# A change to a kernel

A Trainium2 kernel in raw Bass. Each change is traced through the code before it is run; then its result is given, and at the end why.

## The inputs

From the reference program:

~~~python
D_MODEL = 2048
BATCH = 1
SEQ = 256
DEPTH = 1
MIX_WIDTH = D_MODEL
ATT_HEADS = 8
ATT_HEAD_DIM = (MIX_WIDTH // 2) // ATT_HEADS
ATT_WIDTH = ATT_HEADS * ATT_HEAD_DIM
DILATED_CONFIGS = ((128, 1), (512, 4), (2048, 16))
RET_HEADS = 8
RET_V_DIM = (MIX_WIDTH - ATT_WIDTH) // RET_HEADS
RET_K_DIM = RET_V_DIM // 2
RET_QK_WIDTH = RET_HEADS * RET_K_DIM
RET_WIDTH = RET_HEADS * RET_V_DIM
RET_CHUNK = 128
IN_WIDTHS = (ATT_WIDTH, ATT_WIDTH, ATT_WIDTH, RET_QK_WIDTH, RET_QK_WIDTH, RET_WIDTH, RET_WIDTH)
IN_WIDTH = sum(IN_WIDTHS)
IN_SPLITS = tuple(int(i) for i in np.cumsum(IN_WIDTHS)[:-1])
D_FF = ((8 * D_MODEL // 3 + 255) // 256) * 256
N_ADA = 9
EPS = 1e-6
kernel_name = 'hybrid_dilated_attn_retention_macaron_adaln'
_drawn_inputs = setup_inputs
def setup_inputs(seed: int = 0) -> dict:
    key = jax.random.key(seed)
    ks = jax.random.split(key, 16)
    D = D_MODEL
    f32 = jnp.float32
    def nrm(k, shape, scale):
        return jax.random.normal(k, shape, f32) * scale
    def gain(k):
        return 1.0 + 0.01 * jax.random.normal(k, (DEPTH, D), f32)
    return {
        'x': jax.random.normal(ks[0], (BATCH, SEQ, D), f32),
        'c': jax.random.normal(ks[1], (BATCH, D), f32),
        'w_ada': nrm(ks[2], (DEPTH, D, N_ADA * D), 0.5 * D ** -0.5),
        'b_ada': nrm(ks[3], (DEPTH, N_ADA * D), 0.01),
        'g_ffn1': gain(ks[4]),
        'w1_gate': nrm(ks[5], (DEPTH, D, D_FF), D ** -0.5),
        'w1_up': nrm(ks[6], (DEPTH, D, D_FF), D ** -0.5),
        'w1_down': nrm(ks[7], (DEPTH, D_FF, D), D_FF ** -0.5),
        'g_mix': gain(ks[8]),
        'w_in': nrm(ks[9], (DEPTH, D, IN_WIDTH), D ** -0.5),
        'w_out': nrm(ks[10], (DEPTH, MIX_WIDTH, D), MIX_WIDTH ** -0.5),
        'g_ffn2': gain(ks[11]),
        'w2_gate': nrm(ks[12], (DEPTH, D, D_FF), D ** -0.5),
        'w2_up': nrm(ks[13], (DEPTH, D, D_FF), D ** -0.5),
        'w2_down': nrm(ks[14], (DEPTH, D_FF, D), D_FF ** -0.5),
        'g_final': 1.0 + 0.01 * jax.random.normal(ks[15], (D,), f32),
    }
def setup_inputs(seed=0):
    import zlib
    import numpy as np
    out = dict(_drawn_inputs(seed))
    spreads = {}
    factors = {'b_ada': 5.944, 'g_ffn1': 8.0, 'g_mix': 8.0, 'g_ffn2': 8.0, 'g_final': 5.49}
    for name, (base, spread) in spreads.items():
        noise = np.random.default_rng([zlib.crc32(name.encode()), seed]).standard_normal(out[name].shape)
        drawn = base * np.exp(spread * noise) if base else spread * noise
        out[name] = __import__('jax').numpy.asarray(drawn.astype(out[name].dtype))
    for name, factor in factors.items():
        out[name] = (out[name] * factor).astype(out[name].dtype)
    return out
~~~

## The kernel

This version passes the check below. Parts that the changes do not touch are left out, as marked.

~~~python
from contextlib import ExitStack
import numpy as np
import concourse.bass as bass
import concourse.mybir as mybir
F32 = mybir.dt.float32
F32R = mybir.dt.float32r
BF16 = mybir.dt.bfloat16
ALU = mybir.AluOpType
ACT = mybir.ActivationFunctionType
AX = mybir.AxisListType
P = 128
T = 256
D = 2048
DT = D // P
FF = 5632
GW = 512
NT = GW // P
KC = 2
CH = KC * GW
RING = 4
HEADS = 8
DK = 64
MIX_IN = 6144
EPS = 1e-6
ATT_SCALE = 128 ** -0.5
RET_SCALE = DK ** -0.5
NEG = -1.0e30
BODIES = FF // GW
FA = 6
EARLY = 4
LATE = 2
SLICES = DT // KC
SET = 4
GATES = (2, 5, 8)
AQ, AK, AV, RQ, RK, RV, RG = 0, 8, 16, 24, 28, 32, 40
class Group:
    def __init__(self, kind, n, side, chunks, ahead=None, tile0=0, column=0, parted=0, early_side=None):
        self.kind, self.n, self.side, self.chunks, self.count = kind, n, side, list(chunks), len(chunks)
        self.first, self.last = self.chunks[0], self.chunks[-1]
        self.ahead, self.tile0, self.column = ahead, tile0, column
        self.parted, self.early_side = parted, early_side
GATE, UP, DOWN, IN, OUT = "gate", "up", "down", "in", "out"
def early_steps():
    sets = [(8, 9, 10, 11), (4, 5, 6, 7), (0, 1, 2, 3)]
    order = [(0, 0, 0), (0, 1, 0), (1, 0, 0), (0, 1, 1), (1, 1, 0), (1, 0, 1), (1, 1, 1), (1, 0, 2), (1, 1, 2),
             (2, 0, 0), (2, 0, 1), (2, 0, 2), (1, 1, 3), (2, 0, 3), (1, 1, 4), (2, 1, 0), (2, 1, 1), (2, 1, 2), (2, 1, 3)]
    order += [(2, half, s) for s in range(4, SLICES) for half in range(2)]
    return [(g, s) for n, half, s in order for g in sets[n][2 * half:2 * half + 2]]
STEPS = early_steps()
# ... lines 50 to 52 left out
    def add(kind, side, count, first, tile0=0, column=0, early=(), early_side=None):
        g = Group(kind, numbers[kind], side, [*early, *range(first, first + count)], held.get(side), tile0, column,
                  len(early), early_side)
        numbers[kind] += 1
        held[side] = g
        groups.append(g)
# ... lines 59 to 90 left out
GROUPS, MARKS = plan()
WHOLE, PARTED, LATER = GROUPS[:SET], GROUPS[SET:3 * SET], GROUPS[SET:]
ASIDE = sorted(PARTED, key=lambda g: g.chunks[g.parted - 1])
OPEN_END = len(STEPS)
OPEN_W = OPEN_END - 4
CHUNKS = MARKS["end"]
NORM_AT = {1: MARKS["in"] - 1, 2: MARKS["ffn2"] - 1, 3: CHUNKS - 1}
TAIL = 4
QUARTERS = ((0, 0), (0, 1), (1, 0), (1, 1), (0, 2), (1, 2), (0, 3), (1, 3))
UNITS = ((0, 0, 2), (0, 2, 2), (0, 4, 4), (1, 0, 2), (1, 2, 2), (1, 4, 4), (0, 8, 4), (1, 8, 4), (0, 12, 4), (1, 12, 4))
NU = len(UNITS)
FREED = {q: max(i for i, (t, k, _) in enumerate(UNITS) if QUARTERS.index((t, k // 4)) == q - 4) + 1 for q in range(4, 8)}
HEADS_FROM = MARKS["in"] + 35
ROT_AT = (MARKS["in"] + 57, MARKS["in"] + 65)
RET_FROM = MARKS["in"] + 71
ADA_ORDER = ([16 * v + k for s in range(SLICES) for v in (1, 0) for k in (2 * s, 2 * s + 1)]
             + [16 * v + k for v in (2, 4, 3, 5, 7, 6, 8) for k in range(DT)])
ADA_PACE = ((OPEN_W + 2, 0), (MARKS["in"] - 8, 82), (MARKS["in"] + 6, 82), (MARKS["in"] + 33, 91),
            (MARKS["out"], 91), (MARKS["out"] + 20, 96), (MARKS["ffn2"] + 10, 96), (MARKS["ffn2"] + 78, 112))
def ada_chunks():
    at = []
    for (c0, n0), (c1, n1) in zip(ADA_PACE, ADA_PACE[1:]):
        at += [c0 + (c1 - c0) * (i + 1) // (n1 - n0) - 1 for i in range(n1 - n0)]
    return at
ADA_AT = ada_chunks()
ADA_EARLY = SLICES * 4
LOW_UNTIL = PARTED[5].last - 8
ADA_LOW = sum(at <= LOW_UNTIL for at in ADA_AT)
def vector_done(v):
    return ADA_AT[max(i for i, m in enumerate(ADA_ORDER) if m // DT == v) - ADA_EARLY]
def schedule():
    table = {}
    def put(chunk, *stages):
        table.setdefault(chunk, []).extend(stages)
# ... lines 125 to 129 left out
        def units(name, *numbers):
            return [(name, (n, u)) for u in numbers]
# ... lines 132 to 149 left out
    for g in GROUPS:
        e = g.last
        if g.kind == GATE:
            put(e, ("silu", g.n))
        elif g.kind == UP:
            put(e, ("product", g.n))
            turn = e + 2 if g not in WHOLE else OPEN_END + 2 * g.n
            put(turn, ("turn_hid", g.n))
            put(turn + 1, ("hid_lo", g.n))
        elif g.kind == IN:
            put(e, ("in_keep", g.n))
        else:
            n = next((n for n, c in NORM_AT.items() if c - 4 * g.count < e <= c), None)
            if e not in NORM_AT.values():
                put(e, ("residual", res))
                if n is not None:
                    put(e, ("squares", 4 * n + g.column))
                    if n == 3:
                        put(e + 2, ("final_gain", g.column))
                    if g.column == 2:
                        put(e + 2, ("partial", n))
            else:
                boundary(n, res)
            res += 1
    for i, g in enumerate(PARTED):
        put(g.ahead.last + (0 if g.kind == GATE else 2), ("restore", i))
    h0 = HEADS_FROM
    for h in range(HEADS):
        put(h0 + 3 * h, ("turn_qk", h))
        put(h0 + 3 * h + 1, ("scores", h), ("mask", h))
        put(h0 + 3 * h + 2, ("exp", h))
        put(h0 + 3 * h + 3, ("probs", h))
        put(h0 + 3 * h + 4, ("turn_p", h))
        put(h0 + 3 * h + 5, ("attend", h), ("split_att", h))
    for i, c in enumerate(ROT_AT):
        put(c, ("rotate", i))
    for j in range(4):
        put(ROT_AT[1] + 2 + j, ("turn_qk", HEADS + j))
    for h in range(HEADS):
        put(RET_FROM + 2 * h, ("ret_scores", h))
        put(RET_FROM + 2 * h + 1, ("ret_out", h))
        put(RET_FROM + 2 * h + 2, ("stats", h))
    put(RET_FROM + 9, ("std", 0))
    for h in range(4):
        put(RET_FROM + 11 + h, ("norm_o", h))
    put(RET_FROM + 17, ("std", 1), ("silu_g", 0))
    for p in range(2):
        put(RET_FROM + 18 + p, ("gated", 2 * p), ("gated", 2 * p + 1))
        put(RET_FROM + 19 + p, ("turn_y", p))
        put(RET_FROM + 20 + p, ("split_ret", p))
    for h in range(4, 8):
        put(RET_FROM + 17 + h // 2, ("norm_o", h))
    for p in range(2, 4):
        put(RET_FROM + 25, *([("silu_g", 1)] if p == 2 else []), ("gated", 2 * p), ("gated", 2 * p + 1))
        put(RET_FROM + 25 + p, ("turn_y", p))
        put(RET_FROM + 25 + p, ("split_ret", p))
    return table
SCHEDULE = schedule()
def ring():
    extra = {NORM_AT[n] + 1 + i: RING + i for n in (1, 2) for i in range(2)}
    slot, before, user, turn = [], [], {}, 0
    for c in range(CHUNKS):
        if c in extra:
            at = extra[c]
        else:
            at, turn = turn % RING, turn + 1
        slot.append(at)
        before.append(user.get(at))
        user[at] = c
    return slot, before
SLOT, BEFORE = ring()
def opening():
    order = [("ada", 0), ("ada", 1), ("inverse", 0), ("ada", 2), ("ada", 3), ("scale", 0), ("w", 0), ("low", 0)]
# ... lines 223 to 237 left out
OPENING = opening()
def ada_done(c):
    return ADA_EARLY + sum(at <= c for at in ADA_AT)
TABLE = [("ident", P), ("eps", 2), ("cos", T), ("sin", T), ("mask", 3 * P), ("count", 3 * P), ("decay", HEADS * T)]
EARLY_COLS = sum(n for _, n in TABLE[:2])
def tables():
    i = np.arange(P)
    part = {"ident": np.eye(P), "eps": np.full((P, 2), EPS)}
    angle = np.repeat(np.float32(1.0) / (np.float32(10000.0) ** np.linspace(0, 1, DK // 2, dtype=np.float32)), 2)
    at = np.arange(T, dtype=np.float32).reshape(2, P).T[:, :, None]
    theta = (at * angle[i % DK][None, None, :]).astype(np.float32).astype(np.float64)
    sign = np.where(i % 2 == 0, -1.0, 1.0)
    part["cos"], part["sin"] = np.cos(theta).reshape(P, T), (np.sin(theta) * sign).reshape(P, T)
# ... lines 251 to 254 left out
    far = np.arange(T)[None, :] - i[:, None]
    log_g = np.log(1.0 - 2.0 ** (-5.0 - np.arange(HEADS)))
    part["decay"] = np.concatenate(
        [np.where(far >= 0, np.exp(np.maximum(far, 0) * lg) * RET_SCALE, 0.0) for lg in log_g], 1)
    return np.concatenate([part[n] for n, _ in TABLE], 1).astype(np.float32)
def build(nc, x_in, c_in, w_ada, b_ada, gains_in, g_final, w_all, table_in_hbm, out_t):
    with ExitStack() as ctx:
        def sb(name, shape, dt=F32):
            return ctx.enter_context(nc.sbuf_tensor(name, shape, dt))
        def sem(name):
            return ctx.enter_context(nc.semaphore(name))
        gate_hbm = nc.dram_tensor("gate_rows", (3, D), F32).ap()
        HID_BYTES = FA * NT * 2 * T * 4
# ... lines 268 to 274 left out
        raw = sb("w_raw", [P, RING, CH])
        s0 = sb("scratch0", [P, 2 * GW])
        s1 = sb("scratch1", [P, 2 * GW])
        s2 = sb("scratch2", [P, 2 * GW])
        s3 = sb("scratch3", [P, 2 * GW])
        tab = sb("table", [P, table_in_hbm.shape[1]])
        ada = sb("ada", [P, 9 * DT])
# ... lines 282 to 292 left out
        rinv = sb("inverse_root", [P, 2])
        var = sb("var", [P, 3, 2 * HEADS])
        mv = sb("mean_var", [P, 2 * HEADS, 2])
        stats = sb("stats", [P, 2, 6])
        mx = sb("score_max", [P, 2, 2])
        nmx = sb("neg_max", [P, 2, 2])
# ... lines 299 to 305 left out
        hid = nc.alloc_sbuf_tensor_at("hidden", [P, FA * NT, 2 * T], F32R, offset=low)
        proj = nc.alloc_sbuf_tensor_at("projections", [P, MIX_IN // P, T], F32, offset=low)
        proj_r = nc.alloc_sbuf_tensor_at("projections_split", [P, MIX_IN // P, T], F32R, offset=low)
        ada_early = nc.alloc_sbuf_tensor_at("ada_early", [P, EARLY, D], F32, offset=low)
        xnt = nc.alloc_sbuf_tensor_at("x_turned", [P, DT, T], F32, offset=low + EARLY * D * 4)
        ada_low = nc.alloc_sbuf_tensor_at("ada_raw_low", [P, LATE, D], F32, offset=low + EARLY * D * 4)
        ps = ctx.enter_context(nc.psum_tensor("banks", [P, 8, 512], F32))
# ... lines 313 to 317 left out
        mask, count = tb["mask"], tb["count"]
        junk = s0[:, :].bitcast(BF16)
        c_in_sem = sem("c_in")
        ident_in = sem("ident_in")
# ... lines 322 to 330 left out
        early_in = [sem(f"early_in{i}") for i in range(EARLY)]
        ada_in = [sem(f"ada_in{i}") for i in range(LATE)]
        c_ready = sem("c_ready")
        hi_ready = sem("hi_ready")
        lo_ready = sem("lo_ready")
        w_free = sem("w_free")
        ada_step = sem("ada_step")
        gate_ready = sem("gate_ready")
        gate_out = sem("gate_out")
        gate_in = sem("gate_in")
        silu_ready = sem("silu_ready")
        hid_f32 = sem("hid_f32")
        hid_turned = sem("hid_turned")
        hid_hi = sem("hid_hi")
        hid_ready = sem("hid_ready")
        in_kept = sem("in_kept")
        res_free = sem("res_free")
        res_step = sem("res_step")
        sq_ready = sem("sq_ready")
        part_ready = sem("part_ready")
        rinv_ready = sem("rinv_ready")
        half_done = sem("half_done")
        mod_hi = sem("mod_hi")
        gained = sem("gained")
        root_ready = sem("root_ready")
        scl_ready = sem("scl_ready")
        xn_ready = sem("xn_ready")
        xt_done = sem("xt_done")
        xt_kept = sem("xt_kept")
        mod_f32 = sem("mod_f32")
        mod_ready = sem("mod_ready")
        dve_step = sem("dve_step")
        qk_turned = sem("qk_turned")
        qk_kept = sem("qk_kept")
        g_silu = sem("g_silu")
        rot_kept = sem("rot_kept")
        ra_done = sem("ra_done")
        ra_kept = sem("ra_kept")
        ro_done = sem("ro_done")
        ro_kept = sem("ro_kept")
        var_ready = sem("var_ready")
        std_ready = sem("std_ready")
        y_ret = sem("y_ret")
        y_turned = sem("y_turned")
        y_hi = sem("y_hi")
        y_ready = sem("y_ready")
        sc_done = sem("sc_done")
        sc_masked = sem("sc_masked")
        max_ready = sem("max_ready")
        exp_ready = sem("exp_ready")
        p_ready = sem("p_ready")
        pt_done = sem("pt_done")
        pt_kept = sem("pt_kept")
        ao_done = sem("ao_done")
        out_act = sem("out_act")
        out_dve = sem("out_dve")
        out_stored = sem("out_stored")
        block = ctx.enter_context(nc.Block())
        def hid_tiles(b):
            n = b % BODIES
            first = NT * (n if n < FA else n - FA)
            return slice(first, first + NT)
        def hid_buf(b):
            return (s1, s2)[b % 2]
        def by_tile(bank, n):
            return ps[:, bank:bank + (n + 1) // 2, :].rearrange("p b (n t) -> p (b n) t", t=T)
        def aside(i):
            at = i % 2 * 2 * GW
            if i < 4:
                return araw[:, i // 2, at:at + 2 * GW]
            if i < 6:
                return gate_row[:, at:at + 2 * GW]
            return tab[:, EARLY_COLS + at:EARLY_COLS + at + 2 * GW]
        def group(kind, n):
            return next(g for g in GROUPS if g.kind == kind and g.n == n)
        def both(buf):
            return buf.rearrange("p (b n) -> p b n", b=2)
        def scaled(q):
            return (s1, s2)[q % 2]
        def w_parts(c):
            at = SLOT[c]
            return (whi[:, at, :], wlo[:, at, :]) if at < RING else (whx[:, at - RING, :], wlx[:, at - RING, :])
        def unit_count(m):
            return SLICES + NU * (m[0] - 1) + m[1] + 1
        def xn_buf(t, q):
            return scaled(q)[:, t * GW:t * GW + GW]
        def xn_count(n, t, q):
            return 4 + 8 * (n - 1) + QUARTERS.index((t, q)) + 1
        def turned(u):
            t, k, count = UNITS[u]
            return ps[:, 4 + QUARTERS.index((t, k // 4)) % 4, k % 4 * P:(k % 4 + count) * P]
        def plain_unit(u):
            t, k, count = UNITS[u]
            at = 512 * (QUARTERS.index((t, k // 4)) % 2) + k % 4 * P
            return s3[:, at:at + count * P]
        def last_before(n, u):
            quarter = QUARTERS.index((UNITS[u][0], UNITS[u][1] // 4)) - 2
            if quarter < 0:
                return SLICES + NU * (n - 1)
            return SLICES + NU * (n - 1) + max(i for i, (t, k, _) in enumerate(UNITS) if QUARTERS.index((t, k // 4)) == quarter) + 1
        def plain(j):
            return s3[:, 512 * (j % 2):512 * (j % 2) + 512]
        def y_split(k):
            hi, lo = (AQ + k, AK + k) if k < HEADS else (RV + k - HEADS, RG + k - HEADS)
            return proj_r[:, hi, :], proj_r[:, lo, :]
        def y_pair(p):
            return proj_r[:, RV + 2 * p:RV + 2 * p + 2, :], proj_r[:, RG + 2 * p:RG + 2 * p + 2, :]
        def y_bank(p):
            return 6 + p % 2
        def turned_pair(n):
            first, second = (AQ + n, AK + n) if n < HEADS else (RQ + n - HEADS, RK + n - HEADS)
            return proj[:, first:second + 1:second - first, :]
        def att_buf(s, h):
            return s[:, (h % 2) * 512:(h % 2) * 512 + 3 * P]
        RES_GROUPS = [g for g in GROUPS if g.kind in (DOWN, OUT)]
        IN_GROUPS = [g for g in GROUPS if g.kind == IN]
        @block.sync
        def _(sp):
            def w_chunk(c):
                if c >= RING:
                    sp.wait_ge(lo_ready, c - RING + 1)
                sp.dma_start(raw[:, c % RING, :], w_all[c]).then_inc(raw_in[c % RING], 16)
            def early_tile(i):
                if i >= EARLY:
                    sp.wait_ge(ada_step, i - EARLY + 1)
                sp.dma_start(ada_early[:, i % EARLY, :], w_ada[i]).then_inc(early_in[i % EARLY], 16)
            def late_tile(i):
                if i - ADA_EARLY >= LATE:
                    sp.wait_ge(ada_step, i - LATE + 1)
                else:
                    sp.wait_ge(mod_f32, SLICES)
                if i < ADA_EARLY + ADA_LOW:
                    place = ada_low
                else:
                    sp.wait_ge(restored, 4)
                    place = araw
                sp.dma_start(place[:, i % LATE, :], w_ada[i]).then_inc(ada_in[i % LATE], 16)
            def gate_store(layer):
                sp.wait_ge(gate_ready, layer + 1)
                sp.dma_start(gate_hbm[layer].rearrange("(p j) -> p j", j=DT), gate_col[:, :]).then_inc(gate_out, 16)
            def gate_load(layer):
                sp.wait_ge(gate_out, 16 * layer + 16)
                if layer == 0:
                    sp.wait_ge(restored, 6)
                else:
                    sp.wait_ge(res_free, (8, 12)[layer - 1])
                sp.dma_start(gate_row[:, :], gate_hbm[layer:layer + 1].to_broadcast([P, D])).then_inc(gate_in, 16)
            sp.dma_start(c_col[:, :], c_in).then_inc(c_in_sem, 16)
            sp.dma_start(tab[:, 0:EARLY_COLS], table_in_hbm[:, 0:EARLY_COLS]).then_inc(ident_in, 16)
# ... lines 480 to 527 left out
        def _(act):
            def w_hi(c):
                act.wait_ge(raw_in[c % RING], 16 * (c // RING + 1))
                if BEFORE[c] is not None:
                    act.wait_ge(w_free, BEFORE[c] + 1)
                if SLOT[c] >= RING:
                    act.wait_ge(ada_step, ada_done(c))
                nc.scalar.copy(w_parts(c)[0], raw[:, c % RING, :]).then_inc(hi_ready, 1)
            def set_group_aside(g):
                act.wait_ge(w_free, g.chunks[g.parted - 1] + 1)
                nc.scalar.copy(both(aside(PARTED.index(g))), ps[:, 2 * g.early_side:2 * g.early_side + 2, :]).then_inc(set_aside, 1)
            def restore(i):
                g = PARTED[i]
                act.wait_ge(set_aside, len(PARTED))
                if g.kind == GATE:
                    act.wait_ge(silu_ready, g.ahead.n + 1)
                else:
                    act.wait_ge(hid_f32, g.ahead.n + 1)
                nc.scalar.copy(ps[:, 2 * g.side:2 * g.side + 2, :], both(aside(i))).then_inc(restored, 1)
            def silu(b):
                g = group(GATE, b)
                act.wait_ge(w_free, g.last + 1)
                if b >= 2:
                    act.wait_ge(hid_turned, b - 1)
                nc.scalar.activation(both(hid_buf(b)[:, :]), ps[:, 2 * g.side:2 * g.side + 2, :], ACT.Silu).then_inc(silu_ready, 1)
            def hid_high(b):
                act.wait_ge(hid_turned, b + 1)
                if b == 0:
                    act.wait_ge(ada_step, ADA_EARLY)
                elif b == 4:
                    act.wait_ge(ada_step, ADA_EARLY + ADA_LOW)
                nc.scalar.copy(hid[:, hid_tiles(b), 0:T], by_tile(4, NT)).then_inc(hid_hi, 1)
            def in_keep(i):
                g = IN_GROUPS[i]
                act.wait_ge(w_free, g.last + 1)
                for t in range(2):
                    ins = nc.scalar.copy(proj[:, g.tile0:g.tile0 + NT, t * P:t * P + P],
                                         ps[:, 2 * g.side + t, :].rearrange("p (n i) -> p n i", i=P))
                ins.then_inc(in_kept, 1)
            def squares(m):
                n, q = m // 4, m % 4
                act.wait_ge(sq_ready, 5 * n - 3 + q)
                for t in range(2):
                    act.wait_ge(res_step, 2 * (RES_AT[n] + q) + t + 1)
                    ins = nc.scalar.activation(s3[:, t * GW:t * GW + GW], xs[:, t, GW * q:GW * q + GW], ACT.Square,
                                               accum_out=ssq[:, t, q:q + 1])
                ins.then_inc(sq_ready, 1)
            def tail_squares(m):
                n, t = m // 2, m % 2
                act.wait_ge(res_step, 2 * (RES_AT[n] + 3) + t + 1)
                nc.scalar.activation(s2[:, t * GW:t * GW + GW], xs[:, t, 3 * GW:], ACT.Square,
                                     accum_out=ssq[:, t, 3:4]).then_inc(sq_ready, 1)
            def warm_root(n):
                nc.scalar.activation(warm[:, n:n + 1], eps[:, 0:1], ACT.Sqrt)
            def take_root(m):
                n, t = m // 2, m % 2
                act.wait_ge(part_ready, n)
                act.wait_ge(sq_ready, 5 * n - 3 + 3 + t + 1)
                nc.scalar.activation(root[:, t:t + 1], ssq[:, t, 3:4], ACT.Sqrt, bias=part[:, t:t + 1],
                                     scale=1.0 / D).then_inc(root_ready, 1)
            def normed_first(q):
                if q >= 2:
                    act.wait_ge(xt_done, 2 * (q - 2) + 2)
                for t in range(2):
                    ins = nc.scalar.activation(xn_buf(t, q), xs[:, t, GW * q:GW * q + GW], ACT.Copy, scale=rinv[:, t:t + 1])
                ins.then_inc(xn_ready, 1)
            def keep_x(j):
                act.wait_ge(xt_done, j + 1)
                nc.scalar.copy(xnt[:, 2 * j:2 * j + 2, :], by_tile(j, 2)).then_inc(xt_kept, 1)
            def modulate_first(j):
                act.wait_ge(const_in, 32)
                act.wait_ge(scl_ready, j + 1)
                act.wait_ge(xt_kept, j + 1)
                if j >= 2:
                    act.wait_ge(mod_ready, j - 1)
                for t, k in enumerate((2 * j, 2 * j + 1)):
                    ins = nc.scalar.activation(plain(j)[:, t * T:t * T + T], xnt[:, k, :], ACT.Identity, scale=scl[:, k:k + 1],
                                               bias=ada[:, k:k + 1])
                ins.then_inc(mod_f32, 1)
                if j < 2:
                    return
                act.wait_ge(mod_f32, j + 1)
                nc.scalar.copy(xsp[:, 2 * j:2 * j + 2, 0:T], plain(j).rearrange("p (n t) -> p n t", t=T)).then_inc(mod_hi, 1)
            def modulate(m):
                n, u = m
                t, k0, tiles = UNITS[u]
                act.wait_ge(scl_ready, SLICES + n)
                act.wait_ge(xt_done, unit_count((n, max(i for i, (half, k, _) in enumerate(UNITS) if (half, k // 4) == (t, k0 // 4)))))
                act.wait_ge(mod_ready, last_before(n, u))
                for i in range(tiles):
                    k = k0 + i
                    ins = nc.scalar.activation(plain_unit(u)[:, i * P:i * P + P], turned(u)[:, i * P:i * P + P], ACT.Identity,
                                               scale=scl[:, k:k + 1], bias=ada[:, 3 * n * DT + k:3 * n * DT + k + 1])
                ins.then_inc(mod_f32, 1)
            def final(t):
                act.wait_ge(rinv_ready, 6 + t)
                act.wait_ge(gained, 2)
                nc.scalar.activation(xs[:, t, 0:2 * GW], xs[:, t, 0:2 * GW], ACT.Copy, scale=rinv[:, t:t + 1]).then_inc(out_act, 1)
            def keep_qk(n):
                act.wait_ge(qk_turned, n + 1)
                nc.scalar.copy(turned_pair(n), ps[:, 7, :].rearrange("p (n t) -> p n t", t=T)).then_inc(qk_kept, 1)
            def exp(h):
                act.wait_ge(max_ready, h + 1)
                e = att_buf(s0, h)
                nc.scalar.activation(e[:, 0:P], e[:, 0:P], ACT.Exp, bias=nmx[:, h % 2, 0:1])
                nc.scalar.activation(e[:, P:3 * P], e[:, P:3 * P], ACT.Exp, bias=nmx[:, h % 2, 1:2]).then_inc(exp_ready, 1)
            def keep_p(h):
                act.wait_ge(pt_done, h + 1)
                if h >= 2:
                    act.wait_ge(ao_done, h - 1)
                nc.scalar.copy(att_buf(s1, h), ps[:, 5, 0:3 * P]).then_inc(pt_kept, 1)
            def att_hi(h):
                act.wait_ge(ao_done, h + 1)
                nc.scalar.copy(y_split(h)[0], ps[:, 6, 0:T]).then_inc(y_hi, 1)
            def keep_o(h):
                act.wait_ge(ro_done, h + 1)
                nc.scalar.copy(proj[:, RV + h, :], ps[:, 5, 0:T]).then_inc(ro_kept, 1)
            def std(half):
                act.wait_ge(var_ready, half + 1)
                c = slice(HEADS * half, HEADS * half + HEADS)
                nc.scalar.activation(var[:, 2, c], var[:, 1, c], ACT.Sqrt).then_inc(std_ready, 1)
            def silu_g(half):
                act.wait_ge(in_kept, len(IN_GROUPS) - 1 + half)
                g = proj[:, RG + 4 * half:RG + 4 * half + 4, :]
                nc.scalar.activation(g, g, ACT.Silu).then_inc(g_silu, 1)
            def ret_hi(p):
                act.wait_ge(y_turned, p + 1)
                nc.scalar.copy(y_pair(p)[0], by_tile(y_bank(p), 2)).then_inc(y_hi, 1)
            stage = {"silu": silu, "restore": restore, "turn_hid": hid_high, "in_keep": in_keep, "squares": squares, "root": take_root,
                     "tail_squares": tail_squares, "warm_root": warm_root, "final": final, "mod": modulate, "turn_qk": keep_qk, "exp": exp, "turn_p": keep_p, "split_att": att_hi,
                     "ret_out": keep_o, "std": std, "silu_g": silu_g, "split_ret": ret_hi}
            act.wait_ge(c_in_sem, 16)
            nc.scalar.activation(c_col[:, :], c_col[:, :], ACT.Silu).then_inc(c_col_ready, 1)
            act.wait_ge(ident_in, 16)
            warm_root(0)
            act.wait_ge(c_turned, 1)
            nc.scalar.copy(c_row[:, 0:D // 2], ps[:, 4:6, :].rearrange("p b n -> p (b n)")).then_inc(c_ready, 1)
            for t in range(2):
                act.wait_ge(x_in_sem[t], 16)
# ... lines 667 to 707 left out
        def _(dve):
            steps = [0]
            def then(ins):
                steps[0] += 1
                ins.then_inc(dve_step, 1)
                dve.wait_ge(dve_step, steps[0])
            def w_lo(c):
                dve.wait_ge(hi_ready, c + 1)
                hi, lo = w_parts(c)
                nc.vector.tensor_tensor(lo, raw[:, c % RING, :], hi.bitcast(F32), ALU.subtract).then_inc(lo_ready, 1)
# ... lines 718 to 729 left out
            def set_gate(layer):
                v = GATES[layer]
                dve.wait_ge(ada_step, max(i for i, m in enumerate(ADA_ORDER) if m // DT == v) + 1)
                if layer > 0:
                    dve.wait_ge(gate_out, 16 * layer)
                nc.vector.tensor_scalar(gate_col[:, :], ada[:, v * DT:v * DT + DT], (0.5, 1.0, 0.5)[layer], None,
                                        ALU.mult).then_inc(gate_ready, 1)
            def mod_scale(n, tiles=slice(0, DT), done=None):
                v = 3 * n + 1
                dve.wait_ge(ada_step, max(i for i, m in enumerate(ADA_ORDER) if m // DT in (v, v - 1)) + 1 if n else done)
                nc.vector.scalar_tensor_tensor(out=scl[:, tiles], in0=ada[:, v * DT + tiles.start:v * DT + tiles.stop], scalar=1.0,
                                               in1=gain[:, n, tiles], op0=ALU.add, op1=ALU.mult).then_inc(scl_ready, 1)
            def product(b):
                g, gate = group(UP, b), hid_buf(b)[:, :]
                dve.wait_ge(w_free, g.last + 1)
                dve.wait_ge(silu_ready, b + 1)
                nc.vector.tensor_tensor(both(gate), both(gate), ps[:, 2 * g.side:2 * g.side + 2, :], ALU.mult).then_inc(hid_f32, 1)
            def hid_low(b):
                dve.wait_ge(hid_hi, b + 1)
                tiles = hid_tiles(b)
                nc.vector.tensor_tensor(hid[:, tiles, T:2 * T], by_tile(4, NT), hid[:, tiles, 0:T].bitcast(F32),
                                        ALU.subtract).then_inc(hid_ready, 1)
            def residual(r):
                g = RES_GROUPS[r]
                cols = slice(GW * g.column, GW * g.column + GW)
                dve.wait_ge(w_free, g.last + 1)
                dve.wait_ge(gate_in, 16 * (1 if r < 8 else 2 if r < 12 else 3))
# ... lines 757 to 766 left out
            def tail_residual(m):
                r, t = m // 2, m % 2
                g = RES_GROUPS[r]
                cols = slice(GW * g.column, GW * g.column + GW)
                if t == 0:
                    dve.wait_ge(half_done, TAIL_NUMBER[r])
# ... lines 773 to 783 left out
            def partial(n):
                dve.wait_ge(sq_ready, 5 * n)
                then(nc.vector.tensor_reduce(total[:, :], ssq[:, :, 0:3], AX.X, ALU.add))
                nc.vector.tensor_scalar(part[:, :], total[:, :], 1.0 / D, EPS, ALU.mult, ALU.add).then_inc(part_ready, 1)
            def inverse(m):
                n, t = m // 2, m % 2
                dve.wait_ge(root_ready, 2 * n + t)
                ins = nc.vector.reciprocal(rinv[:, t:t + 1], root[:, t:t + 1])
                ins.then_inc(rinv_ready, 1)
                dve.wait_ge(rinv_ready, 2 * n + t)
            def final_gain(q):
                dve.wait_ge(sq_ready, 5 * 3 - 3 + q + 1)
                dve.wait_ge(final_in, 16)
                cols = slice(GW * q, GW * q + GW)
                for t in range(2):
                    ins = nc.vector.tensor_tensor(xs[:, t, cols], xs[:, t, cols], c_row[:, cols], ALU.mult)
                ins.then_inc(gained, 1)
            def final(t):
                if t == 0:
                    dve.wait_ge(gained, 3)
                x = xs[:, t, 3 * GW:]
                nc.vector.scalar_tensor_tensor(out=x, in0=x, scalar=rinv[:, t:t + 1], in1=c_row[:, 3 * GW:],
                                               op0=ALU.mult, op1=ALU.mult)
                x = xs[:, t, 2 * GW:3 * GW]
                nc.vector.tensor_scalar(x, x, rinv[:, t:t + 1], None, ALU.mult).then_inc(out_dve, 1)
            def normed(m):
                n, (t, q) = m[0], QUARTERS[m[1]]
                if q >= 2:
                    last = max(u for u, (half, k, _) in enumerate(UNITS) if half == t and k // 4 == q - 2)
                    dve.wait_ge(xt_done, unit_count((n, last)))
                nc.vector.tensor_scalar(xn_buf(t, q), xs[:, t, GW * q:GW * q + GW], rinv[:, t:t + 1], None,
                                        ALU.mult).then_inc(xn_ready, 1)
            def low_first(j):
                pair = xsp[:, 2 * j:2 * j + 2, :]
                if j < 2:
                    dve.wait_ge(mod_f32, j + 1)
                    then(nc.vector.tensor_copy(pair[:, :, 0:T], plain(j).rearrange("p (n t) -> p n t", t=T)))
                else:
                    dve.wait_ge(mod_hi, j - 1)
                nc.vector.tensor_tensor(pair[:, :, T:2 * T], plain(j).rearrange("p (n t) -> p n t", t=T),
                                        pair[:, :, 0:T].bitcast(F32), ALU.subtract).then_inc(mod_ready, 1)
            def split_x(m):
                t, k, tiles = UNITS[m[1]]
                y = plain_unit(m[1]).rearrange("p (n t) -> p n t", t=P)
                hi = xsp[:, k:k + tiles, t * P:t * P + P]
                lo = xsp[:, k:k + tiles, T + t * P:T + t * P + P]
                dve.wait_ge(mod_f32, unit_count(m))
                then(nc.vector.tensor_copy(hi, y))
                nc.vector.tensor_tensor(lo, y, hi.bitcast(F32), ALU.subtract).then_inc(mod_ready, 1)
            def mask_scores(h):
# ... lines 834 to 836 left out
                else:
                    dve.wait_ge(ada_step, ada_done(HEADS_FROM + 1))
                e = att_buf(s0, h)
                nc.vector.scalar_tensor_tensor(out=e, in0=ps[:, 4, 0:3 * P], scalar=ATT_SCALE, in1=mask,
                                               op0=ALU.mult, op1=ALU.add).then_inc(sc_masked, 1)
                dve.wait_ge(sc_masked, h + 1)
                nc.vector.tensor_reduce(mx[:, h % 2, 0:1], e[:, 0:P], AX.X, ALU.max)
                then(nc.vector.tensor_reduce(mx[:, h % 2, 1:2], e[:, P:3 * P], AX.X, ALU.max))
                nc.vector.tensor_scalar(nmx[:, h % 2, :], mx[:, h % 2, :], -1.0, None, ALU.mult).then_inc(max_ready, 1)
            def probs(h):
                dve.wait_ge(exp_ready, h + 1)
                e = att_buf(s0, h)
                cuts = (slice(0, P), slice(P, 3 * P))
                for b, cut in enumerate(cuts):
                    ins = nc.vector.tensor_tensor_reduce(e[:, cut], e[:, cut], count[:, cut], 1.0, 0.0, ALU.mult,
                                                         ALU.add, den[:, h % 2, b:b + 1])
                then(ins)
                then(nc.vector.reciprocal(rden[:, h % 2, :], den[:, h % 2, :]))
                for b, cut in enumerate(cuts):
                    ins = nc.vector.tensor_scalar(e[:, cut], e[:, cut], rden[:, h % 2, b:b + 1], None, ALU.mult)
                ins.then_inc(p_ready, 1)
            def att_lo(h):
                dve.wait_ge(y_hi, h + 1)
                hi, lo = y_split(h)
                nc.vector.tensor_tensor(lo, ps[:, 6, 0:T], hi.bitcast(F32), ALU.subtract).then_inc(y_ready, 1)
            def rotated(i):
                dve.wait_ge(in_kept, RQ // NT + i + 1)
                if i > 0:
                    dve.wait_ge(rot_kept, i)
                x = proj[:, RQ + 4 * i:RQ + 4 * i + 4, :]
                u = s3[:, :].rearrange("p (n t) -> p n t", t=T)
                v = s2[:, :].rearrange("p (n t) -> p n t", t=T)
                def everywhere(table):
                    return table.unsqueeze(1).to_broadcast([P, 4, table.shape[1]])
                nc.vector.tensor_tensor(u, x, everywhere(cos), ALU.mult)
                nc.vector.tensor_tensor(v[:, :, 0:T:2], x[:, :, 1:T:2], everywhere(sin[:, 0:T:2]), ALU.mult)
                then(nc.vector.tensor_tensor(v[:, :, 1:T:2], x[:, :, 0:T:2], everywhere(sin[:, 1:T:2]), ALU.mult))
                nc.vector.tensor_tensor(x, u, v, ALU.add).then_inc(rot_kept, 1)
            def decayed(h):
                dve.wait_ge(ra_done, h + 1)
                if h >= 2:
                    dve.wait_ge(ro_done, h - 1)
                a, dec = att_buf(s2, h), tb["decay"][:, h * T:h * T + T]
                nc.vector.tensor_tensor(a[:, 0:T], ps[:, 4, 0:T], dec, ALU.mult)
                nc.vector.tensor_tensor(a[:, T:T + P], ps[:, 4, T:T + P], dec[:, 0:P], ALU.mult).then_inc(ra_kept, 1)
            def head_stats(h):
                dve.wait_ge(ro_kept, h + 1)
                nc.vector.bn_stats(stats[:, 0, :], proj[:, RV + h, 0:P])
                then(nc.vector.bn_stats(stats[:, 1, :], proj[:, RV + h, P:T]))
                nc.vector.bn_aggr(mv[:, 2 * h, :], stats[:, 0, :])
                then(nc.vector.bn_aggr(mv[:, 2 * h + 1, :], stats[:, 1, :]))
            def inverse_var(half):
                c = slice(HEADS * half, HEADS * half + HEADS)
                then(nc.vector.tensor_scalar(var[:, 0, c], mv[:, c, 1], EPS, None, ALU.add))
                nc.vector.reciprocal(var[:, 1, c], var[:, 0, c]).then_inc(var_ready, 1)
            def norm_o(h):
                dve.wait_ge(std_ready, h // 4 + 1)
                for t in range(2):
                    o, m = proj[:, RV + h, t * P:t * P + P], 2 * h + t
                    ins = nc.vector.tensor_scalar(o, o, mv[:, m, 0:1], var[:, 2, m:m + 1], ALU.subtract, ALU.mult)
                then(ins)
            def gated(h):
                dve.wait_ge(g_silu, h // 4 + 1)
                g = proj[:, RG + h, :]
                nc.vector.tensor_tensor(g, proj[:, RV + h, :], g, ALU.mult).then_inc(y_ret, 1)
            def ret_lo(p):
                dve.wait_ge(y_hi, HEADS + p + 1)
                hi, lo = y_pair(p)
                nc.vector.tensor_tensor(lo, by_tile(y_bank(p), 2), hi.bitcast(F32), ALU.subtract).then_inc(y_ready, 1)
            stage = {"ada": ada_tile, "gate_col": set_gate, "mod_scale": mod_scale, "product": product, "hid_lo": hid_low,
                     "residual": residual, "tail_residual": tail_residual, "partial": partial, "inverse": inverse,
                     "final_gain": final_gain, "final": final, "xn": normed, "split_x": split_x, "mask": mask_scores,
                     "probs": probs, "split_att": att_lo, "rotate": rotated, "ret_scores": decayed, "stats": head_stats,
                     "std": inverse_var, "norm_o": norm_o, "gated": gated, "split_ret": ret_lo}
            dve.wait_ge(c_turned, 2)
            nc.vector.tensor_copy(c_row[:, D // 2:], ps[:, 6:8, :].rearrange("p b n -> p (b n)")).then_inc(c_ready, 1)
            dve.wait_ge(c_ready, 2)
            dve.wait_ge(const_in, 32)
            for kind, n in OPENING:
                if kind == "ada":
                    ada_tile(n)
                elif kind == "inverse":
                    dve.wait_ge(root_ready, 1)
                    nc.vector.reciprocal(rinv[:, :], root[:, :]).then_inc(rinv_ready, 1)
                elif kind == "w":
                    w_lo(n)
                elif kind == "scale":
                    mod_scale(0, slice(2 * n, 2 * n + 2), 4 * n + 4)
                else:
                    low_first(n)
            for c in range(OPEN_W - RING, CHUNKS):
                for name, n in SCHEDULE.get(c, ()):
                    if name in stage:
                        stage[name](n)
                if c + RING < CHUNKS:
                    w_lo(c + RING)
        @block.tensor
        def _(pe):
            def product_chunk(c, x, k0, bank, first, last, tokens=(0, 1)):
                whole, rest = w_parts(c)
                for k in range(k0, k0 + KC):
                    at = (k - k0) * GW
                    hi, lo = whole[:, at:at + GW], rest[:, at:at + GW]
                    for t in tokens:
                        x_hi, x_lo = x(k, t)
                        o = ps[:, bank + t, :]
                        nc.tensor.matmul(o, x_hi, hi, start=(first and k == k0), stop=False, skip_group_check=True)
                        nc.tensor.matmul(o, x_hi, lo, start=False, stop=False, skip_group_check=True)
                        ins = nc.tensor.matmul(o, x_lo, hi, start=False, stop=(last and k == k0 + KC - 1), skip_group_check=True)
# ... lines 946 to 948 left out
            def halves(x):
                return lambda k, t: (x[:, k, t * P:t * P + P], x[:, k, T + t * P:T + t * P + P])
            def mixed(k, t):
                hi, lo = y_split(k)
                return hi[:, t * P:t * P + P], lo[:, t * P:t * P + P]
            def banks_free(g):
                if g.kind == GATE:
                    pe.wait_ge(silu_ready, g.n + 1)
                elif g.kind == UP:
                    pe.wait_ge(hid_f32, g.n + 1)
                elif g.kind == IN:
                    pe.wait_ge(in_kept, g.n + 1)
                else:
                    pe.wait_ge(res_free, RES_GROUPS.index(g) + 1)
            def turn_hid(b):
                pe.wait_ge(hid_f32, b + 1)
                if b == 0:
                    pe.wait_ge(silu_ready, 2)
                else:
                    pe.wait_ge(hid_ready, b)
                h, turned = hid_buf(b), by_tile(4, NT)
                for n in range(NT):
                    for t in range(2):
                        ins = nc.tensor.transpose(turned[:, n, t * P:t * P + P], h[:, t * GW + n * P:t * GW + n * P + P], ident)
                ins.then_inc(hid_turned, 1)
            def turn_x(j):
                pe.wait_ge(xn_ready, j // 2 + 1)
                x = scaled(j // 2)
                for k in (2 * j, 2 * j + 1):
                    for t in range(2):
                        ins = nc.tensor.transpose(ps[:, j, k % 2 * T + t * P:k % 2 * T + t * P + P],
                                                  x[:, t * GW + k % 4 * P:t * GW + k % 4 * P + P], ident)
                ins.then_inc(xt_done, 1)
            def turn_unit(n, u):
                t, k, tiles = UNITS[u]
                quarter = QUARTERS.index((t, k // 4))
                pe.wait_ge(xn_ready, xn_count(n, t, k // 4))
                if quarter >= 4:
                    pe.wait_ge(mod_f32, SLICES + NU * (n - 1) + FREED[quarter])
                x = xn_buf(t, k // 4)
                for i in range(tiles):
                    at = (k % 4 + i) * P
                    ins = nc.tensor.transpose(turned(u)[:, i * P:i * P + P], x[:, at:at + P], ident)
                ins.then_inc(xt_done, 1)
            def turn_qk(n):
                if n < HEADS:
                    pe.wait_ge(in_kept, AK // NT + n // NT + 1)
                else:
                    pe.wait_ge(rot_kept, 2)
                if n >= 1:
                    pe.wait_ge(qk_kept, n)
                pair = turned_pair(n)
                for i in range(2):
                    for t in range(2):
                        ins = nc.tensor.transpose(ps[:, 7, i * T + t * P:i * T + t * P + P], pair[:, i, t * P:t * P + P], ident)
                ins.then_inc(qk_turned, 1)
            def scores(h):
                if h == 0:
                    pe.wait_ge(table_in, 16)
                else:
                    pe.wait_ge(sc_masked, h)
                pe.wait_ge(qk_kept, h + 1)
                q, k = proj[:, AQ + h, :], proj[:, AK + h, :]
                nc.tensor.matmul(ps[:, 4, 0:P], q[:, 0:P], k[:, 0:P], start=True, stop=True)
                nc.tensor.matmul(ps[:, 4, P:3 * P], q[:, P:T], k, start=True, stop=True).then_inc(sc_done, 1)
            def turn_p(h):
                pe.wait_ge(p_ready, h + 1)
                if h >= 1:
                    pe.wait_ge(pt_kept, h)
                e = att_buf(s0, h)
                for b in range(3):
                    ins = nc.tensor.transpose(ps[:, 5, b * P:b * P + P], e[:, b * P:b * P + P], ident)
                ins.then_inc(pt_done, 1)
            def attend(h):
                pe.wait_ge(pt_kept, h + 1)
                pe.wait_ge(in_kept, AV // NT + h // NT + 1)
                if h >= 1:
                    pe.wait_ge(y_ready, h)
                pt, v = att_buf(s1, h), proj[:, AV + h, :]
                nc.tensor.matmul(ps[:, 6, 0:T], v[:, 0:P], pt[:, 0:T], start=True, stop=False, skip_group_check=True)
                nc.tensor.matmul(ps[:, 6, P:T], v[:, P:T], pt[:, T:T + P], start=False, stop=True,
                                 skip_group_check=True).then_inc(ao_done, 1)
            def ret_scores(h):
                pe.wait_ge(qk_kept, HEADS + h // 2 + 1)
                if h == 0:
                    pe.wait_ge(sc_masked, HEADS)
                else:
                    pe.wait_ge(ra_kept, h)
                rows = slice(DK * (h % 2), DK * (h % 2) + DK)
                q, k = proj[rows, RQ + h // 2, :], proj[rows, RK + h // 2, :]
                nc.tensor.matmul(ps[:, 4, 0:T], k[:, 0:P], q, start=True, stop=True)
                nc.tensor.matmul(ps[:, 4, T:T + P], k[:, P:T], q[:, P:T], start=True, stop=True).then_inc(ra_done, 1)
            def ret_out(h):
                pe.wait_ge(ra_kept, h + 1)
                pe.wait_ge(in_kept, RV // NT + h // NT + 1)
                if h == 0:
                    pe.wait_ge(pt_kept, HEADS)
                else:
                    pe.wait_ge(ro_kept, h)
                a, v = att_buf(s2, h), proj[:, RV + h, :]
                nc.tensor.matmul(ps[:, 5, 0:P], a[:, 0:P], v[:, 0:P], start=True, stop=True)
                nc.tensor.matmul(ps[:, 5, P:T], a[:, P:T], v[:, 0:P], start=True, stop=False)
                nc.tensor.matmul(ps[:, 5, P:T], a[:, T:T + P], v[:, P:T], start=False, stop=True).then_inc(ro_done, 1)
            def turn_y(p):
                pe.wait_ge(y_ret, 2 * p + 2)
                if p == 0:
                    pe.wait_ge(y_ready, HEADS)
                elif p == 1:
                    pe.wait_ge(qk_kept, HEADS + 4)
                else:
                    pe.wait_ge(y_ready, HEADS + p - 1)
                for i in range(2):
                    for t in range(2):
                        ins = nc.tensor.transpose(by_tile(y_bank(p), 2)[:, i, t * P:t * P + P],
                                                  proj[:, RG + 2 * p + i, t * P:t * P + P], ident)
                ins.then_inc(y_turned, 1)
            stage = {"turn_hid": turn_hid, "turn_qk": turn_qk, "scores": scores, "turn_p": turn_p,
                     "attend": attend, "ret_scores": ret_scores, "ret_out": ret_out, "turn_y": turn_y}
            def operand(g, i):
                if g in WHOLE or g in PARTED:
                    pe.wait_ge(mod_ready, i + 1)
                elif g.kind == DOWN:
                    if g.column == 0 and i % 2 == 0:
                        before = RES_GROUPS.index(g) // 4
                        done = (0, FA, None, BODIES, BODIES + FA)[before]
                        pe.wait_ge(hid_ready, done + i // 2 + 1)
                    return halves(hid)
                elif g.kind == OUT:
                    if g.column == 0:
                        pe.wait_ge(y_ready, 2 * i + 2 if i < 4 else HEADS + i - 3)
                    return mixed
                return halves(xsp)
# ... lines 1081 to 1148 left out
RES_AT = {1: 4, 2: 8, 3: 16}
TAIL_NUMBER = {7: 1, 11: 2, 19: 3}
def chunks(w):
    k, n = w.shape
    return w.reshape(k // (KC * P), KC, P, n // GW, GW).transpose(3, 0, 2, 1, 4).reshape(n // GW, k // (KC * P), P, CH)
def columns(v):
    return np.ascontiguousarray(v.reshape(-1, P).T)
# ... lines 1156 to 1171 left out
def ada_in_order(w):
    w = w.T.reshape(9, D, D)
    tiles = [w[v].reshape(P, DT, D).transpose(1, 0, 2) if v in GATES else w[v].reshape(DT, P, D) for v in range(9)]
    return np.ascontiguousarray(np.concatenate(tiles, 0)[ADA_ORDER])
def ada_columns(b):
    b = b.reshape(9, D)
    return np.ascontiguousarray(np.concatenate(
        [b[v].reshape(P, DT) if v in GATES else columns(b[v]) for v in range(9)], 1))
def kernel(x, c, w_ada, b_ada, g_ffn1, w1_gate, w1_up, w1_down, g_mix, w_in, w_out,
# ... lines 1181 to 1195 left out
    args = [nc.dram_tensor(name, a.shape, F32, kind="ExternalInput").ap() for name, a in arrays.items()]
    out = nc.dram_tensor("out_t", (P, 2, D), F32, kind="ExternalOutput").ap()
# ... lines 1198 to 1202 left out
~~~

## The check

Each version is built for the chip and then run in the instruction-level simulator with its race detector on. The run must end, and the outputs must be finite and agree with the reference within bounds. A version can fail by a data race, a semaphore race, a deadlock, NaN or inf, wrong values, a read of memory that it has not written, or a refusal by the build. The simulator fills memory that was never written with NaN and refuses most reads of bytes that still belong to an earlier tile.

## Change 1, to the kernel above

~~~diff
--- before.py
+++ after.py
@@ -183,6 +183,7 @@
         put(h0 + 3 * h + 5, ("attend", h), ("split_att", h))
     for i, c in enumerate(ROT_AT):
         put(c, ("rotate", i))
+    put(ROT_AT[1], ("clear", 0), ("clear", 1))
     for j in range(4):
         put(ROT_AT[1] + 2 + j, ("turn_qk", HEADS + j))
     for h in range(HEADS):
@@ -364,6 +365,7 @@
         qk_kept = sem("qk_kept")
         g_silu = sem("g_silu")
         rot_kept = sem("rot_kept")
+        cleared = sem("cleared")
         ra_done = sem("ra_done")
         ra_kept = sem("ra_kept")
         ro_done = sem("ro_done")
@@ -440,6 +442,9 @@
         def turned_pair(n):
             first, second = (AQ + n, AK + n) if n < HEADS else (RQ + n - HEADS, RK + n - HEADS)
             return proj[:, first:second + 1:second - first, :]
+        def alone(p):
+            buf = (s3, s0)[p // 2].rearrange("p (n h t) -> p n h t", n=2, h=2)
+            return buf[:, p % 2, :, :]
         def att_buf(s, h):
             return s[:, (h % 2) * 512:(h % 2) * 512 + 3 * P]
         RES_GROUPS = [g for g in GROUPS if g.kind in (DOWN, OUT)]
@@ -625,6 +630,14 @@
                 nc.scalar.activation(xs[:, t, 0:2 * GW], xs[:, t, 0:2 * GW], ACT.Copy, scale=rinv[:, t:t + 1]).then_inc(out_act, 1)
             def keep_qk(n):
                 act.wait_ge(qk_turned, n + 1)
+                if n >= HEADS:
+                    act.wait_ge(cleared, 2)
+                    q = ps[:, 7, 0:T]
+                    for i in range(2):
+                        rows = slice(DK * i, DK * i + DK)
+                        nc.scalar.copy(alone(n - HEADS)[rows, i, :], q[rows, :])
+                    nc.scalar.copy(proj[:, RK + n - HEADS, :], ps[:, 7, T:2 * T]).then_inc(qk_kept, 1)
+                    return
                 nc.scalar.copy(turned_pair(n), ps[:, 7, :].rearrange("p (n t) -> p n t", t=T)).then_inc(qk_kept, 1)
             def exp(h):
                 act.wait_ge(max_ready, h + 1)
@@ -872,6 +885,16 @@
                 nc.vector.tensor_tensor(v[:, :, 0:T:2], x[:, :, 1:T:2], everywhere(sin[:, 0:T:2]), ALU.mult)
                 then(nc.vector.tensor_tensor(v[:, :, 1:T:2], x[:, :, 0:T:2], everywhere(sin[:, 1:T:2]), ALU.mult))
                 nc.vector.tensor_tensor(x, u, v, ALU.add).then_inc(rot_kept, 1)
+            def clear(buf):
+                if buf == 0:
+                    dve.wait_ge(rot_kept, 2)
+                else:
+                    dve.wait_ge(y_ready, HEADS)
+                for p in range(2 * buf, 2 * buf + 2):
+                    for i in range(2):
+                        rows = slice(DK * (1 - i), DK * (1 - i) + DK)
+                        ins = nc.vector.memset(alone(p)[rows, i, :], 0.0)
+                ins.then_inc(cleared, 1)
             def decayed(h):
                 dve.wait_ge(ra_done, h + 1)
                 if h >= 2:
@@ -906,7 +929,7 @@
             stage = {"ada": ada_tile, "gate_col": set_gate, "mod_scale": mod_scale, "product": product, "hid_lo": hid_low,
                      "residual": residual, "tail_residual": tail_residual, "partial": partial, "inverse": inverse,
                      "final_gain": final_gain, "final": final, "xn": normed, "split_x": split_x, "mask": mask_scores,
-                     "probs": probs, "split_att": att_lo, "rotate": rotated, "ret_scores": decayed, "stats": head_stats,
+                     "probs": probs, "split_att": att_lo, "rotate": rotated, "clear": clear, "ret_scores": decayed, "stats": head_stats,
                      "std": inverse_var, "norm_o": norm_o, "gated": gated, "split_ret": ret_lo}
             dve.wait_ge(c_turned, 2)
             nc.vector.tensor_copy(c_row[:, D // 2:], ps[:, 6:8, :].rearrange("p b n -> p (b n)")).then_inc(c_ready, 1)
@@ -1034,8 +1057,7 @@
                     pe.wait_ge(sc_masked, HEADS)
                 else:
                     pe.wait_ge(ra_kept, h)
-                rows = slice(DK * (h % 2), DK * (h % 2) + DK)
-                q, k = proj[rows, RQ + h // 2, :], proj[rows, RK + h // 2, :]
+                q, k = alone(h // 2)[:, h % 2, :], proj[:, RK + h // 2, :]
                 nc.tensor.matmul(ps[:, 4, 0:T], k[:, 0:P], q, start=True, stop=True)
                 nc.tensor.matmul(ps[:, 4, T:T + P], k[:, P:T], q[:, P:T], start=True, stop=True).then_inc(ra_done, 1)
             def ret_out(h):
~~~

### Trace

1. The hunks, in the diff's order.
 - `schedule`: adds stages `("clear", 0), ("clear", 1)` at `ROT_AT[1]` = in+65, after the `rotate` stages are put.
 - Semaphores: one new name, `cleared`.
 - `alone(p)`: a view of s3 (p 0, 1) or s0 (p 2, 3), shape [128, 2, 256].
 - `keep_qk` (ScalarE): for n >= 8, waits `cleared`, makes two half-row copies from PSUM bank 7 into `alone`, and one copy into proj RK.
 - `clear` (VectorE): waits, four memsets on s3 or s0, increments `cleared`.
 - VectorE stage table: gains `clear`.
 - `ret_scores` (TensorE): q and k now have 128 rows instead of 64, with q read from `alone`.

2. Shape of `alone`. s3 and s0 are [128, 1024] F32. `"p (n h t) -> p n h t", n=2, h=2` gives t = 256. p=0 takes s3 columns 0..511, p=1 s3 512..1023, p=2 s0 0..511, p=3 s0 512..1023. The eight heads get disjoint 256-column strips. `rearrange` is called on the tensor itself, while other lines slice first, as in `s3[:, :].rearrange`. The Bass programming notes show `tensor.rearrange(...)` directly, so the call is a documented form. A small doubt stays with the builder.

3. Is every byte of a strip written before TensorE reads it? For i=0, the memset takes `rows = slice(64, 128)` and the copy takes `slice(0, 64)`. For i=1, the memset takes 0..64 and the copy 64..128. Each covers all 256 columns. `clear(0)` runs p = 0, 1 and `clear(1)` runs p = 2, 3; n = 8..11 gives p = 0..3 in the copies. All 128 rows of all eight strips are covered, so no NaN fill remains.

4. Are the values right? `turn_qk(8+p)` puts tile RQ+p in bank 7 columns 0..255 and tile RK+p in 256..511. The copies read `q = ps[:, 7, 0:T]` at the same rows as they write, and RK gets `ps[:, 7, T:2 * T]`. Head h formerly used rows 64*(h%2) onward of both tiles. It now contracts over 128 rows, where the other head's 64 rows of q are 0.0 and those of k are finite. Those products add exact zeros. For h=5, `alone(2)[:, 1, :]` holds rows 64..127 of RQ+2 and RK+2 is the key tile, which is the same pair as before. proj RQ is no longer replaced by its transpose; the printed lines that read RQ are `rotated` and `turn_qk`, both wanting the unturned tile.

5. Operand legality. The memsets are VectorE on SBUF, with start partition 0 or 64. The copies are ScalarE, PSUM to SBUF, F32, with equal start partitions. Both matmul operands start at partition 0 in SBUF, with K=128, and outputs of 256 and 128 columns fit bank 4 as before. One semaphore more is small against the 256 on the core, of which some are reserved.

6. Can the s3 memsets hit bytes that `rotated` still uses? `rotated` writes u over all of s3, and its last add reads u and increments `rot_kept`. `rotate` is put in the loop before `clear`, and `put` extends a list, so `rotated(1)` is issued first at in+65. `clear(0)` then has `dve.wait_ge(rot_kept, 2)`, which is reached only when that add completes. The Trainium skill's page on the Vector engine says that its DRAIN alone is not a visibility fence. Earlier ScalarE writers of s3, such as `modulate`, already had to be over when `rotated(0)` took the buffer at in+57.

7. Can the s0 memsets hit attention data? Head 7 is scheduled at 35+21 = in+56: exp at +58, probs +59, turn_p +60, attend and split_att +61. TensorE's transposes in `turn_p(7)` are the last readers of s0. The chain is pt_done 8, then `keep_p(7)` gives pt_kept 8, `attend(7)` gives ao_done 8, `att_hi(7)` gives y_hi 8, and `att_lo(7)` gives y_ready 8. `clear(1)` waits `y_ready, HEADS`. ScalarE's exp(7) and VectorE's probs(7) come before those transposes in the same chain. Every old access to s0 is therefore complete.

8. Does `junk`, which is s0 as BF16, get written between the clear and the last retention read? `ada_tile` is left out; `junk` is assumed to be its scratch. `ADA_PACE` runs (in+33, 91) to (out, 91), which yields no tiles. The next piece, (out, 91) to (out+20, 96), starts at out+4-1 = out+3. `plan` is left out, so out is not printed exactly; MIX_IN/512 = 12 groups of 8 chunks suggests in+96. `ret_scores(7)` is at in+71+14 = in+85. VectorE passes `decayed(7)`, with `dve.wait_ge(ra_done, 8)`, before any stage at out+3. The final read of s0 is ordered before that junk write.

9. Who writes s3 next? `squares` for the OUT groups writes s3 on ScalarE after out. `keep_o(3)` waits ro_done 4, `ret_out(3)` follows ra_kept 4, and that follows ra_done 4, the last read of s3. ScalarE issues `keep_o(3)` at in+78, well before those squares. The later `plain_unit` writes come later still.

10. Is `cleared` sound? `clear(0)` and `clear(1)` each attach one increment to the fourth memset, giving 1 and then 2. All increments come from VectorE's in-order queue, and the skill calls that queue strict FIFO, so the last memset's completion covers the three before it. `keep_qk` waits for 2 and thus needs both. No other line clears or waits on it.

11. Can the new waits deadlock? ScalarE meets `cleared, 2` first in `keep_qk(8)` at in+67. VectorE reaches the clears at in+65; y_ready 8 comes from its own earlier `att_lo(7)`, and rot_kept 2 from the instruction just before. `att_lo(7)` needs ScalarE's `att_hi(7)` at in+61, earlier in the ScalarE queue. The dependency runs from in+67 back to earlier stages, in+65 and in+61 among them. The chunk loops of ScalarE and TensorE are partly left out. `rotate` is already absent from both their stage tables, so a name absent there is handled.

12. Copies on ScalarE and readers on TensorE. The three copies of `keep_qk(8)` write s3 strips 0 and 1 and RK+0; only the third increments `qk_kept`, and the FIFO order makes that cover the first two. `ret_scores(0)` and (1) wait qk_kept 9, (6) and (7) wait 12, equal to `HEADS + h // 2 + 1`. That wait also carries the memsets, since ScalarE waited `cleared` before copying. Bank 7 is refilled by `turn_qk(9)` only after qk_kept 9, and `turn_y(1)`, also in bank 7, waits 12. The RK overwrite follows qk_turned, so the transposes have already read RK.

13. Weighing. Scratch ownership, coverage of the zeros, counts and the contraction all close on printed lines. The riskiest new access is the memset of s0 while TensorE may still be reading head 7's probabilities; `dve.wait_ge(y_ready, HEADS)` closes it. The remaining doubts are the direct `rearrange` on the tensor and the unprinted place of `out`. The forecast is that the version should run to the end with matching outputs.

Verdict before the run: it passes the check (chance of passing: 91 in 100).

### Result

The version passed the check. It also gave the right result on a Trainium2 chip.

## Why change 1 passed

A near version failed with a data race:

~~~text
RaceCondition: Single-core race (core 0)
WRITE(scratch3) without proper synchronization with prior op READ(scratch3) which is DVE instruction #792, but this WRITE is only synchronized with DVE instructions through #791.
Prior Instruction I-5806 : DVE TensorTensor wait:S[dve_step]>=40 out=[dt.float32@projections_53_set+7168:[[12288, 128], [1, 1024]]] in=[dt.float32@scratch3_set:[[1024, 128], [1, 1024]], dt.float32@scratch2_set:[[1024, 128], [1, 1024]]] op=AluOpType.add  update:S[rot_kept]++1
Current Instruction I-5807 : DVE Memset out=[dt.float32@scratch3_set+65536:[[1024, 64], [1, 256]]] mode=Const constant=0 
~~~

From that version to this one:

~~~diff
--- before.py
+++ after.py
@@ -887,5 +887,7 @@
                 nc.vector.tensor_tensor(x, u, v, ALU.add).then_inc(rot_kept, 1)
             def clear(buf):
-                if buf == 1:
+                if buf == 0:
+                    dve.wait_ge(rot_kept, 2)
+                else:
                     dve.wait_ge(y_ready, HEADS)
                 for p in range(2 * buf, 2 * buf + 2):
~~~

The easiest place to break it is the handover of `s3` on VectorE. `rotated(1)` ends with `nc.vector.tensor_tensor(x, u, v, ALU.add).then_inc(rot_kept, 1)`, where `u` is all of `s3`. The next instruction issued is the first memset of `clear(0)`, into rows 64 to 127, columns 0 to 255 of the same buffer. Queue order alone does not order them for the checker. `if buf == 0: dve.wait_ge(rot_kept, 2)` does, because `rot_kept` reaches 2 only when the second rotation's add has completed.

The near version tested only `if buf == 1:`, so `clear(0)` had no wait. Its message names the pair: I-5806, the TensorTensor add reading `scratch3` and incrementing `rot_kept`, and I-5807, a Memset at `scratch3_set+65536` of 64 rows by 256. With rows of 1024 elements, 65536 is 64 × 1024, partition 64. The memset was synchronized through DVE instruction #791, while the read is #792.

The deciding rule comes from the message: an overwrite on VectorE needs a wait that covers the earlier VectorE reader's completion, or an explicit drain. The Trainium skill's VectorE page measures only same-engine read-after-write; for this write-after-read the chip effect is not run. The `s0` half is closed by `dve.wait_ge(y_ready, HEADS)` in both versions.

The trace in hindsight. The forecast was right. Step 6 decided it: it quoted `dve.wait_ge(rot_kept, 2)` and tied it to the add that reads `u`, the pair in the near version's message. No step traces the code falsely, but step 13 overstates when it says that scratch ownership closes on printed lines, since step 8 had to assume what the unprinted `ada_tile` does.

Step 13 ranked the `s0` memset as riskiest, though the near run broke on `s3`. Step 6 leaned on the VectorE page, whose measured cases are read-after-write, so the message is the firmer ground.

Step 8 rested on the unprinted `ada_tile` and on a guess for the place of `out`; step 11 rested partly on unprinted chunk loops. Step 6 asserted without a line that earlier ScalarE writers of `s3` were over. The pass settles for the checker these points and step 2's doubt about `rearrange` on the tensor.

To carry over. When a change gives a scratch buffer a new writer on the engine that last read it, find the wait that covers that reader's completion (here `rot_kept` at its final count), or an explicit drain. Check each buffer branch separately, since here `s3` and `s0` have different last readers.
